# A change to a kernel

A Trainium2 kernel in Tile. Each change is traced through the code before it is run; then its result is given, and at the end why.

## The inputs

From the reference program:

~~~python
D_MODEL = 2048
BATCH = 1
SEQ = 512
DEPTH = 1
CHUNK = 64
D_MIX = D_MODEL
D_A = D_MIX // 2
D_B = D_MIX - D_A
GROUP_DIM = 64
N_GROUPS_A = D_A // GROUP_DIM
N_GROUPS_B = D_B // GROUP_DIM
CONV_A_WIDTH = 3
CONV_B_WIDTH = 31
D_IN = 3 * D_A + 2 * D_B
D_FF = 4 * D_MODEL
EPS = 1e-6
kernel_name = "hybrid_shortconv_conformer_conv_block"
_drawn_inputs = setup_inputs
def setup_inputs(seed: int = 0) -> dict:
    key = jax.random.key(seed)
    ks = jax.random.split(key, 16)
    f32 = jnp.float32
    def normal(k, shape, scale):
        return jax.random.normal(k, shape, f32) * scale
    def gain(k, n):
        return jnp.ones((DEPTH, n), f32) + normal(k, (DEPTH, n), 0.02)
    return {
        "x": normal(ks[0], (BATCH, SEQ, D_MODEL), 1.0),
        "mix_pre_gain": gain(ks[1], D_MODEL),
        "w_in": normal(ks[2], (DEPTH, D_MODEL, D_IN), D_MODEL ** -0.5),
        "conv_a_w": normal(ks[3], (DEPTH, CONV_A_WIDTH, D_A), CONV_A_WIDTH ** -0.5),
        "conv_b_w": normal(ks[4], (DEPTH, CONV_B_WIDTH, D_B), CONV_B_WIDTH ** -0.5),
        "conv_b_bias": normal(ks[5], (DEPTH, D_B), 0.02),
        "ln_b_gain": gain(ks[6], D_B),
        "ln_b_bias": normal(ks[7], (DEPTH, D_B), 0.02),
        "w_out": normal(ks[8], (DEPTH, D_MIX, D_MODEL), D_MIX ** -0.5),
        "mix_post_gain": gain(ks[9], D_MODEL),
        "mlp_pre_gain": gain(ks[10], D_MODEL),
        "w_up": normal(ks[11], (DEPTH, D_MODEL, D_FF), D_MODEL ** -0.5),
        "w_down": normal(ks[12], (DEPTH, D_FF, D_MODEL), D_FF ** -0.5),
        "mlp_post_gain": gain(ks[13], D_MODEL),
    }
def setup_inputs(seed=0):
    import zlib
    import numpy as np
    out = dict(_drawn_inputs(seed))
    spreads = {}
    factors = {'conv_b_bias': 3.24,
     'ln_b_gain': 5.826,
     'ln_b_bias': 7.285,
     'mix_post_gain': 3.732,
     'mlp_pre_gain': 13.362,
     'mlp_post_gain': 17.156}
    for name, (base, spread) in spreads.items():
        noise = np.random.default_rng([zlib.crc32(name.encode()), seed]).standard_normal(out[name].shape)
        drawn = base * np.exp(spread * noise) if base else spread * noise
        out[name] = __import__('jax').numpy.asarray(drawn.astype(out[name].dtype))
    for name, factor in factors.items():
        out[name] = (out[name] * factor).astype(out[name].dtype)
    return out
~~~

## The kernel

This version passes the check below.

~~~python
from collections import deque
from contextlib import ExitStack
import concourse.bass as bass
import concourse.tile as tile
from concourse import mybir
from concourse._compat import with_exitstack
F32 = mybir.dt.float32
F32R = mybir.dt.float32r
AF = mybir.ActivationFunctionType
ALU = mybir.AluOpType
P = 128
S = 512
TOK = S // 2
D = 2048
DA = 1024
FF = 8192
EPS = 1e-6
KT = D // P
HALF = KT // 2
WCOLS = HALF * P
TAPS_A = 3
TAPS_B = 31
NB = DA // P
N_UP = FF // P
CHUNK = HALF
N_CHUNK = N_UP // CHUNK
START = 4
UP_PLAIN = 8
MT_B, MT_C, MT_V, MT_VAL, MT_GATE = (i * NB for i in range(5))
_PAR = {}
_at = 0
for _name, _n in (
    ("mix_pre_gain", KT),
    ("conv_a_w", TAPS_A * NB),
    ("conv_b_w", TAPS_B * NB),
    ("conv_b_bias", NB),
    ("ln_b_gain", NB),
    ("ln_b_bias", NB),
    ("mix_post_gain", KT),
    ("mlp_pre_gain", KT),
    ("mlp_post_gain", KT),
):
    _PAR[_name] = _at
    _at += _n
N_PAR = _at
@with_exitstack
def encoder_block(ctx: ExitStack, tc: tile.TileContext, x, par, w_in, w_out, w_up, w_down, out):
    nc = tc.nc
    pool = lambda name, bufs, **kw: ctx.enter_context(tc.tile_pool(name=name, bufs=bufs, **kw))
    const = pool("const", 1)
    stats = pool("stats", 2)
    tmp = pool("tmp", 9)
    raws = pool("raws", 6)
    slots = pool("slots", 42)
    psum = pool("psum", 7, space=bass.MemoryType.PSUM)
    psum_stat = pool("psum_stat", 1, space=bass.MemoryType.PSUM)
    dram = pool("dram", 1, space=bass.MemoryType.DRAM)
    ctx.enter_context(tc.manual_schedule())
    serial = iter(range(1 << 20))
    new = lambda p, shape, dt, tag: p.tile(shape, dt, name=f"{tag}_{next(serial)}", tag=tag)
    scratch = lambda cols=S: new(tmp, [P, cols], F32, "tmp")
    slot = lambda shape, dt=F32: new(slots, shape, dt, "slot")
    bank = lambda cols=S: new(psum, [P, cols], F32, "bank")
    par_sb = const.tile([P, N_PAR], F32, name="par_sb")
    nc.scalar.dma_start(par_sb[:, :KT], par[:, :KT])
    col = lambda name, i: par_sb[:, _PAR[name] + i : _PAR[name] + i + 1]
    ones = const.tile([P, P], F32, name="ones")
    nc.gpsimd.memset(ones, 1.0)
    eps = const.tile([P, 1], F32, name="eps")
    nc.gpsimd.memset(eps, EPS)
    def split(value, hi, lo, gain=None):
        if gain is None:
            nc.scalar.activation(hi, value, AF.Copy)
            nc.vector.tensor_tensor(lo, value, hi.bitcast(F32), op=ALU.subtract)
        else:
            nc.scalar.activation(hi, value, AF.Copy, scale=gain)
            nc.vector.scalar_tensor_tensor(
                out=lo, in0=value, scalar=gain, in1=hi.bitcast(F32), op0=ALU.mult, op1=ALU.subtract
            )
    def split_pair(value, gain=None):
        t = slot([P, 2, S], F32R)
        split(value, t[:, 0, :], t[:, 1, :], gain)
        return t
    class Stationary:
        def __init__(self):
            self.ahead = 1
            self.sources, self.raw, self.jobs, self.high, self.parts = [], [], [], [], []
            self.taken = 0
        def source(self, ap):
            self.sources.append(ap)
            return len(self.sources) - 1
        def load(self, upto):
            while len(self.raw) < min(upto, len(self.sources)):
                t = new(raws, [P, WCOLS], F32, "raw")
                nc.sync.dma_start(t, self.sources[len(self.raw)])
                self.raw.append(t)
        def get(self, n):
            self.load(n + 1)
            return self.raw[n]
        def pieces(self, count):
            assert not self.raw and not self.parts
            for n in range(count):
                self.raw.append(new(raws, [P, WCOLS], F32, "raw"))
                self.high.append(None)
                self.parts.append((slot([P, WCOLS], F32R), slot([P, WCOLS], F32R)))
            raw, parts = list(self.raw), list(self.parts)
            def load(i):
                c = slice(i * 2 * P, (i + 1) * 2 * P)
                for n in range(count):
                    nc.sync.dma_start(raw[n][:, c], self.sources[n][:, c])
            def cut(i):
                c = slice(i * 2 * P, (i + 1) * 2 * P)
                for n in range(count):
                    split(raw[n][:, c], *(t[:, c] for t in parts[n]))
            return load, cut
        def plain(self, ap):
            n = self.source(ap)
            self.jobs.append((lambda: self.get(n), n + 1))
        def strassen(self, l11, l12, l21, l22):
            n11, n21, n22, n12 = (self.source(a) for a in (l11, l21, l22, l12))
            s = {}
            def add(name, a, b, op=ALU.subtract):
                s[name] = slot([P, WCOLS])
                nc.vector.tensor_tensor(s[name], a, b, op=op)
            def p1():
                return self.get(n11)
            def p6():
                add("s1", self.get(n21), self.get(n22), ALU.add)
                add("s2", s["s1"], self.get(n11))
                return s["s2"]
            def p5():
                return s["s1"]
            def p2():
                return self.get(n12)
            def p7():
                add("s3", self.get(n11), self.get(n21))
                return s["s3"]
            def p4():
                add("s4", self.get(n12), s["s2"])
                return self.get(n22)
            def p3():
                return s["s4"]
            first = n11
            self.jobs += [
                (p1, 0), (p6, 0), (p5, 0), (p2, 0), (p7, first + 2), (p4, first + 4), (p3, first + 4)
            ]
        def prepare(self, upto):
            upto = min(upto, len(self.jobs))
            while len(self.parts) < upto:
                while len(self.high) < min(len(self.parts) + 2, len(self.jobs)):
                    value = self.jobs[len(self.high)][0]()
                    hi = slot([P, WCOLS], F32R)
                    nc.scalar.activation(hi, value, AF.Copy)
                    self.high.append((value, hi))
                value, hi = self.high[len(self.parts)]
                lo = slot([P, WCOLS], F32R)
                nc.vector.tensor_tensor(lo, value, hi.bitcast(F32), op=ALU.subtract)
                done = self.jobs[len(self.parts)][1]
                if done:
                    self.load(done + self.ahead)
                self.parts.append((hi, lo))
        def take(self, n, ahead):
            first = self.taken
            self.taken += n
            self.prepare(self.taken + ahead)
            got = self.parts[first : first + n]
            self.parts[first : first + n] = [None] * n
            return got
    W = Stationary()
    halves = lambda w: [w[:, h * WCOLS : (h + 1) * WCOLS] for h in range(2)]
    def plain_tiles(w, order, group=0):
        for h in range(2):
            for m in order[:group]:
                W.plain(halves(w[m])[h])
        for m in order[group:]:
            for h in halves(w[m]):
                W.plain(h)
    in_plan = [("b", j, m + j) for j in range(NB) for m in (MT_GATE, MT_VAL)]
    in_plan += [("a", j, m + j) for j in range(NB) for m in (MT_C, MT_V, MT_B)]
    plain_tiles(w_in, [m for _, _, m in in_plan], START)
    plain_tiles(w_out, list(range(KT)), START)
    plain_tiles(w_up, list(range(UP_PLAIN)), START)
    for m in range(UP_PLAIN, N_UP, 2):
        W.strassen(*halves(w_up[m]), *halves(w_up[m + 1]))
    for c in range(N_CHUNK - 1):
        for m in range(KT):
            W.plain(w_down[c, m])
    for _ in range(2):
        for m in range(KT):
            W.plain(w_down[N_CHUNK - 1, m])
    def products(ps, blocks, at=None, f=None):
        todo = []
        for (shi, slo), (mhi, mlo) in blocks:
            todo += [(shi, mlo), (slo, mhi)]
        todo += [(shi, mhi) for (shi, _), (mhi, _) in blocks]
        for n, (s, m) in enumerate(todo):
            if n == at:
                f()
            nc.tensor.matmul(ps, s, m, start=n == 0, stop=n == len(todo) - 1)
    def block(part, b):
        return tuple(w[:, b * P : (b + 1) * P] for w in part)
    def both(pair, cols=slice(0, S)):
        return pair[:, 0, cols], pair[:, 1, cols]
    def full_tile(parts, moving):
        ps = bank()
        products(ps, [(block(parts[k // HALF], k % HALF), both(moving[k])) for k in range(KT)])
        return ps
    def together(pss, parts, b, moving, first, last, cols=slice(0, S)):
        mhi, mlo = both(moving, cols)
        for ps, part in zip(pss, parts):
            hi, lo = block(part, b)
            nc.tensor.matmul(ps[:, cols], hi, mlo, start=first, stop=False)
            nc.tensor.matmul(ps[:, cols], lo, mhi, start=False, stop=False)
            nc.tensor.matmul(ps[:, cols], hi, mhi, start=False, stop=last)
    def k_major(n, make_moving, blocks=KT):
        pss = [bank() for _ in range(n)]
        for k in range(blocks):
            b = k % HALF
            if b == 0:
                parts = W.take(n, 0)
            if HALF // 2 <= b and b - HALF // 2 < n:
                W.prepare(W.taken + b - HALF // 2 + 1)
            together(pss, parts, b, make_moving(k), k == 0, k == blocks - 1)
        return pss
    def column_sums(tiles, cols=S):
        ps = new(psum_stat, [P, S], F32, "sums")
        for n, t in enumerate(tiles):
            nc.tensor.matmul(ps[:, :cols], ones, t, start=n == 0, stop=n == len(tiles) - 1)
        return ps[:, :cols]
    def inverse_root(ps, count, cols=S):
        y, v = scratch(cols), scratch(cols)
        nc.scalar.activation(y, ps, AF.Abs_reciprocal_sqrt, scale=1.0 / count, bias=eps)
        nc.vector.tensor_scalar(
            out=v, in0=ps, scalar1=1.0 / count, scalar2=EPS, op0=ALU.mult, op1=ALU.add
        )
        nc.vector.scalar_tensor_tensor(out=v, in0=v, scalar=-0.5, in1=y, op0=ALU.mult, op1=ALU.mult)
        nc.vector.tensor_tensor(v, v, y, op=ALU.mult)
        r = new(stats, [P, cols], F32, "rstd")
        nc.vector.scalar_tensor_tensor(out=r, in0=v, scalar=1.5, in1=y, op0=ALU.add, op1=ALU.mult)
        return r
    class Sum:
        def __init__(self, cols=S):
            self.total, self.cols = None, cols
        def add(self, t):
            if self.total is None:
                self.total = new(stats, [P, self.cols], F32, "sum")
                nc.gpsimd.tensor_copy(self.total, t)
            else:
                nc.gpsimd.tensor_tensor(self.total, self.total, t, op=ALU.add)
        def square(self, t, cols=None):
            sq = scratch(cols or self.cols)
            nc.scalar.activation(sq, t, AF.Square)
            return sq
        def add_square(self, t):
            self.add(self.square(t))
    chains = [deque() for _ in range(3)]
    norm_steps = deque()
    def pump(n):
        while n > 0:
            ready = [c for c in chains if c]
            for c in ready:
                c.popleft()()
            n -= len(ready)
            if not any(chains[:2]) and norm_steps and norm_steps[0][0]:
                cost, f = norm_steps.popleft()
                f()
                n -= cost
            elif not ready:
                return
    def pump_sums():
        if not any(chains[:2]) and norm_steps and not norm_steps[0][0]:
            norm_steps.popleft()[1]()
    xs = {}
    def load_x(upto):
        for k in range(len(xs), min(upto, KT)):
            xs[k] = scratch()
            nc.sync.dma_start(xs[k], x[:, k * S : (k + 1) * S])
    x_sum = Sum()
    load_pieces, cut_pieces = W.pieces(START)
    def mixer_input(k):
        if k % 2 == 0 and k < HALF:
            cut_pieces(k // 2)
        load_x(k + 6)
        t = split_pair(xs[k], col("mix_pre_gain", k))
        x_sum.add_square(xs[k])
        u.append(t)
        return t
    for i in range(HALF // 2):
        load_x(min(2 * i + 1, 5))
        load_pieces(i)
        load_x(min(2 * i + 2, 5))
    nc.scalar.dma_start(par_sb[:, KT:], par[:, KT:])
    W.load(START + 2)
    u = []
    pss = k_major(START, mixer_input)
    W.ahead = 6
    x_sums = column_sums([x_sum.total])
    half_par = const.tile([P, (TAPS_B + 2) * NB], F32, name="half_par")
    half = {}
    for name, at, n in (
        ("conv_b_w", 0, TAPS_B * NB), ("ln_b_gain", TAPS_B * NB, NB), ("ln_b_bias", (TAPS_B + 1) * NB, NB)
    ):
        nc.vector.tensor_scalar(
            out=half_par[:, at : at + n], in0=par_sb[:, _PAR[name] : _PAR[name] + n],
            scalar1=0.5, scalar2=None, op0=ALU.mult,
        )
        half[name] = at
    half_col = lambda name, i: half_par[:, half[name] + i : half[name] + i + 1]
    conv_b, conv_sum = [], Sum()
    norm = {}
    def glu(j, ps_gate, ps_val):
        g = slot([P, TAPS_B - 1 + S])
        nc.gpsimd.memset(g[:, : TAPS_B - 1], 0.0)
        t, v = scratch(), scratch()
        nc.vector.tensor_tensor(t, ps_gate, norm["x"], op=ALU.mult)
        nc.scalar.activation(t, t, AF.Tanh, scale=0.5)
        nc.vector.tensor_tensor(v, ps_val, norm["x"], op=ALU.mult)
        nc.vector.scalar_tensor_tensor(
            out=g[:, TAPS_B - 1 :], in0=t, scalar=1.0, in1=v, op0=ALU.add, op1=ALU.mult
        )
        if j % 2 == 0:
            norm["conv"] = slot([P, 2, S])
        acc = norm["conv"][:, j % 2, :]
        conv_b.append(acc)
        def tap(k):
            w = half_col("conv_b_w", k * NB + j)
            if k == 0:
                nc.vector.tensor_scalar(
                    out=acc, in0=g[:, :S], scalar1=w, scalar2=col("conv_b_bias", j),
                    op0=ALU.mult, op1=ALU.add,
                )
            else:
                nc.vector.scalar_tensor_tensor(
                    out=acc, in0=g[:, k : k + S], scalar=w, in1=acc, op0=ALU.mult, op1=ALU.add
                )
        chains[j % 2].extend((lambda k=k: tap(k)) for k in range(TAPS_B))
        chains[j % 2].append(lambda: conv_sum.add(acc))
    mixed = [None] * KT
    def short_conv(j, ps_c, ps_v, ps_b):
        r = norm["x"]
        c, v, b, t = (scratch() for _ in range(4))
        cv = slot([P, TAPS_A - 1 + S])
        nc.gpsimd.memset(cv[:, : TAPS_A - 1], 0.0)
        for to, ps in ((c, ps_c), (v, ps_v), (b, ps_b)):
            nc.vector.tensor_tensor(to, ps, r, op=ALU.mult)
        def tap(k):
            w = col("conv_a_w", k * NB + j)
            if k == 0:
                nc.vector.tensor_scalar(
                    out=t, in0=cv[:, :S], scalar1=w, scalar2=None, op0=ALU.mult
                )
            else:
                nc.vector.scalar_tensor_tensor(
                    out=t, in0=cv[:, k : k + S], scalar=w, in1=t, op0=ALU.mult, op1=ALU.add
                )
        def finish():
            mixed[j] = split_pair(b)
        chains[2].append(lambda: nc.vector.tensor_tensor(cv[:, TAPS_A - 1 :], c, v, op=ALU.mult))
        chains[2].extend((lambda k=k: tap(k)) for k in range(TAPS_A))
        chains[2].append(lambda: nc.vector.tensor_tensor(b, b, t, op=ALU.mult))
        chains[2].append(finish)
    ln_sum = Sum()
    def ln_mean():
        norm["mean"] = column_sums([conv_sum.total])
    def ln_center(j):
        t = conv_b[j]
        nc.vector.scalar_tensor_tensor(
            out=t, in0=norm["mean"], scalar=-1.0 / DA, in1=t, op0=ALU.mult, op1=ALU.add
        )
        ln_sum.add_square(t)
    def ln_var():
        norm["var"] = column_sums([ln_sum.total])
    def ln_root():
        norm["ln"] = inverse_root(norm["var"], DA)
    scaled = {}
    def ln_scale(j, stage):
        t = conv_b[j]
        if stage == 0:
            nc.vector.tensor_tensor(t, t, norm["ln"], op=ALU.mult)
            nc.scalar.activation(
                t, t, AF.Identity, scale=half_col("ln_b_gain", j), bias=half_col("ln_b_bias", j)
            )
            scaled[j] = scratch()
            nc.scalar.activation(scaled[j], t, AF.Tanh)
        elif stage == 1:
            nc.vector.scalar_tensor_tensor(
                out=t, in0=scaled[j], scalar=1.0, in1=t, op0=ALU.add, op1=ALU.mult
            )
        else:
            mixed[NB + j] = split_pair(t)
    def layer_norm():
        norm_steps.append((0, ln_mean))
        norm_steps.extend((1, lambda j=j: ln_center(j)) for j in range(NB))
        norm_steps.append((0, ln_var))
        norm_steps.append((5, ln_root))
        for i in range(NB + 2):
            for stage in range(3):
                if 0 <= i - stage < NB:
                    norm_steps.append((1, lambda j=i - stage, stage=stage: ln_scale(j, stage)))
    def x_norm():
        norm["x"] = inverse_root(x_sums, D)
    held = {"a": [], "b": []}
    evacuate = [x_norm] + [
        lambda j=j: glu(j, pss[2 * j], pss[2 * j + 1]) for j in range(START // 2)
    ]
    for kind, j, m in in_plan[START:]:
        parts = W.take(2, 2)
        for f in evacuate:
            f()
        evacuate = []
        pump_sums()
        ps = full_tile(parts, u)
        held[kind].append(ps)
        if len(held[kind]) == (2 if kind == "b" else 3):
            evacuate.append(
                lambda f=glu if kind == "b" else short_conv, j=j, a=held[kind]: f(j, *a)
            )
            held[kind] = []
            if kind == "b" and j == NB - 1:
                evacuate.append(layer_norm)
        pump(10)
    last_short = evacuate
    o, o_sum = [None] * KT, Sum()
    def keep_output(m, ps):
        if m % 2 == 0:
            norm["o"] = slot([P, 2, S])
        o[m] = norm["o"][:, m % 2, :]
        nc.scalar.activation(o[m], ps, AF.Copy)
        sq = o_sum.square(ps)
        if m < KT - 1:
            o_sum.add(sq)
        return sq
    def mixed_input(k):
        if k == 0:
            for f in last_short:
                f()
        while mixed[k] is None:
            pump(1)
        return mixed[k]
    lower, upper = slice(0, TOK), slice(TOK, S)
    pss = k_major(START, mixed_input)
    evacuate = [lambda m=m, ps=ps: keep_output(m, ps) for m, ps in enumerate(pss)]
    for m in range(START, KT - 2):
        parts = W.take(2, 2)
        for f in evacuate:
            f()
        ps = full_tile(parts, mixed)
        evacuate = [lambda m=m, ps=ps: keep_output(m, ps)]
    h_dram = dram.tile([P, KT * S], F32, name="h_dram")
    h_sum = Sum()
    xr, rstd_o, mlp_in = [], {}, {}
    def load_xr(k):
        while len(xr) <= min(k // 2, HALF - 1):
            t, n = slot([P, 2, S]), 2 * len(xr)
            nc.sync.dma_start(t, x[:, n * S : (n + 2) * S].rearrange("p (a b) -> p a b", a=2))
            xr.append(t)
    def half_tile(m, cols, **hook):
        ps = bank(TOK)
        n = (m - (KT - 2)) * 2
        products(
            ps,
            [(block(parts[n + k // HALF], k % HALF), both(mixed[k], cols)) for k in range(KT)],
            **hook,
        )
        return ps
    def half_sums(pss, cols):
        squares = [o_sum.square(ps, TOK) for ps in pss]
        rstd_o[cols.start] = column_sums([o_sum.total[:, cols]] + squares, TOK)
    def half_norm(pss, cols):
        for m, ps in zip((KT - 2, KT - 1), pss):
            nc.scalar.activation(o[m][:, cols], ps, AF.Copy)
        rstd_o[cols.start] = inverse_root(rstd_o[cols.start], D, TOK)
    def residual(k, cols):
        h, t = xr[k // 2][:, k % 2, cols], o[k][:, cols]
        if cols.stop - cols.start == S:
            for c in (lower, upper):
                nc.vector.tensor_tensor(t[:, c], t[:, c], rstd_o[c.start], op=ALU.mult)
        else:
            nc.vector.tensor_tensor(t, t, rstd_o[cols.start], op=ALU.mult)
        nc.vector.scalar_tensor_tensor(
            out=h, in0=t, scalar=col("mix_post_gain", k), in1=h, op0=ALU.mult, op1=ALU.add
        )
    def mlp_split(k, cols):
        if k not in mlp_in:
            mlp_in[k] = slot([P, 2, S], F32R)
        h = xr[k // 2][:, k % 2, :]
        split(h[:, cols], *both(mlp_in[k], cols), col("mlp_pre_gain", k))
    def keep_h(k):
        h = xr[k // 2][:, k % 2, :]
        nc.scalar.dma_start(h_dram[:, k * S : (k + 1) * S], h)
        nc.scalar.activation(o[k], h, AF.Copy, scale=col("mlp_pre_gain", k))
        h_sum.add_square(h)
    parts = W.take(4, 0)
    for f in evacuate:
        f()
    norm["o"] = slot([P, 2, S])
    o[KT - 2], o[KT - 1] = (norm["o"][:, n, :] for n in range(2))
    load_xr(3)
    first = [half_tile(m, lower) for m in (KT - 2, KT - 1)]
    second = [half_tile(KT - 2, upper, at=16, f=lambda: half_sums(first, lower))]
    half_norm(first, lower)
    W.prepare(W.taken + START)
    second.append(half_tile(KT - 1, upper))
    HEAD = 4
    parts = W.take(START, 0)
    pss = [bank() for _ in range(START)]
    residual(0, lower)
    for k in range(HEAD):
        if k + 1 < HEAD:
            residual(k + 1, lower)
        mlp_split(k, lower)
        together(pss, parts, k, mlp_in[k], k == 0, False, lower)
        if k == 0:
            half_sums(second, upper)
    half_norm(second, upper)
    residual(0, upper)
    for k in range(HEAD):
        residual(k + 1, upper if k + 1 < HEAD else slice(0, S))
        mlp_split(k, upper)
        together(pss, parts, k, mlp_in[k], False, False, upper)
        load_xr(k + 5)
    for k in range(HEAD):
        keep_h(k)
    for k in range(HEAD, KT):
        b = k % HALF
        if b == 0:
            parts = W.take(START, 0)
        if HALF // 2 <= b and b - HALF // 2 < START:
            W.prepare(W.taken + b - HALF // 2 + 1)
        load_xr(k + 5)
        if k + 1 < KT:
            residual(k + 1, slice(0, S))
        mlp_split(k, slice(0, S))
        together(pss, parts, b, mlp_in[k], False, k == KT - 1)
        keep_h(k)
    z_dram = dram.tile([P, N_UP * S], F32, name="z_dram")
    def relu_squared(m, value, out):
        nc.scalar.activation(out, value, AF.Relu)
        nc.scalar.activation(out, out, AF.Square)
        nc.scalar.dma_start(z_dram[:, m * S : (m + 1) * S], out)
    def h_norm():
        r = inverse_root(column_sums([h_sum.total]), D)
        nc.vector.tensor_tensor(r, r, r, op=ALU.mult)
        norm["h squared"] = r
    add = lambda out, a, b, op=ALU.add: nc.vector.tensor_tensor(out, a, b, op=op)
    t12, t3, t4 = [], [], []
    def right_sums(i):
        even, odd = o[2 * i], o[2 * i + 1]
        if i % 2 == 0:
            t3.append(slot([P, 4, TOK], F32R))
        if i % 4 == 0:
            t4.append(slot([P, 4, TOK]))
        s12, s3 = scratch(), scratch(TOK)
        add(s12[:, lower], even[:, upper], even[:, lower], ALU.subtract)
        add(s12[:, upper], odd[:, upper], s12[:, lower], ALU.subtract)
        add(s3, odd[:, upper], even[:, upper], ALU.subtract)
        add(t4[i // 4][:, i % 4, :], s12[:, upper], odd[:, lower], ALU.subtract)
        t12.append(split_pair(s12))
        split(s3, t3[i // 2][:, i % 2 * 2, :], t3[i // 2][:, i % 2 * 2 + 1, :])
    def last_right_sum(i):
        split(t4[i // 4][:, i % 4, :], *both(mlp_in[2 * i], upper))
    right_factor = {
        "r11": lambda i: both(mlp_in[2 * i], lower),
        "r21": lambda i: both(mlp_in[2 * i + 1], lower),
        "r22": lambda i: both(mlp_in[2 * i + 1], upper),
        "t1": lambda i: both(t12[i], lower),
        "t2": lambda i: both(t12[i], upper),
        "t3": lambda i: (t3[i // 2][:, i % 2 * 2, :], t3[i // 2][:, i % 2 * 2 + 1, :]),
        "t4": lambda i: both(mlp_in[2 * i], upper),
    }
    pending = deque()
    def run_pending():
        while pending:
            pending.popleft()()
    late = [h_norm] + [lambda m=m, ps=ps: relu_squared(m, ps, scratch()) for m, ps in enumerate(pss)]
    for m in range(START, UP_PLAIN):
        parts = W.take(2, 2)
        run_pending()
        ps = full_tile(parts, mlp_in)
        pending.extend(late)
        late = []
        pending.append(lambda m=m, ps=ps: relu_squared(m, ps, scratch()))
        n = HALF // (UP_PLAIN - START)
        for i in range((m - START) * n, (m - START + 1) * n):
            right_sums(i)
    late_sums = deque(range(HALF))
    def product(name):
        (part,) = W.take(1, 3)
        run_pending()
        for _ in range(2):
            if late_sums:
                last_right_sum(late_sums.popleft())
        ps = bank(TOK)
        products(ps, [(block(part, i), right_factor[name](i)) for i in range(HALF)])
        return ps
    def evacuate(f, *args):
        pending.append(lambda: f(*args))
    for m in range(UP_PLAIN, N_UP, 2):
        c1, c2 = scratch(), scratch()
        p1, u = scratch(TOK), scratch(TOK)
        evacuate(nc.scalar.activation, p1, product("r11"), AF.Copy)
        evacuate(add, u, p1, product("t2"))
        p5 = product("t1")
        evacuate(add, c1[:, upper], u, p5)
        evacuate(add, c1[:, lower], p1, product("r21"))
        evacuate(add, u, u, product("t3"))
        evacuate(add, c2[:, upper], u, p5)
        evacuate(add, c2[:, lower], u, product("t4"), ALU.subtract)
        evacuate(relu_squared, m + 1, c2, c2)
        evacuate(add, c1[:, upper], c1[:, upper], product("r22"))
        evacuate(relu_squared, m, c1, c1)
    acc = []
    z, z_raw = {}, {}
    def load_z(k):
        z_raw[k] = scratch()
        nc.sync.dma_start(z_raw[k], z_dram[:, k * S : (k + 1) * S])
    def scale_z(k):
        add(z_raw[k], z_raw[k], norm["h squared"], ALU.mult)
    def split_z(k):
        z[k] = split_pair(z_raw.pop(k))
    def accumulate(c, m, ps, cols):
        if c == 0:
            if m % 2 == 0:
                norm["acc"] = slot([P, 2, S])
            acc.append(norm["acc"][:, m % 2, :])
            nc.scalar.activation(acc[m], ps, AF.Copy)
        else:
            add(acc[m][:, cols], acc[m][:, cols], ps)
    def down_tile(c, m, cols=slice(0, S)):
        (part,) = W.take(1, 3)
        run_pending()
        ps = bank(cols.stop - cols.start)
        products(ps, [(block(part, i), both(z[c * CHUNK + i], cols)) for i in range(CHUNK)])
        pending.append(lambda: accumulate(c, m, ps, cols))
    z_steps = deque()
    def prepare_z(c):
        for i in range(CHUNK + 4):
            for f, behind in ((load_z, 0), (scale_z, 2), (split_z, 4)):
                if 0 <= i - behind < CHUNK:
                    z_steps.append(lambda f=f, k=c * CHUNK + i - behind: f(k))
    def z_step(n):
        while n > 0 and z_steps:
            z_steps.popleft()()
            n -= 1
    def first_z(k):
        while k not in z:
            z_step(1)
        z_step(3)
        return z[k]
    prepare_z(0)
    pending.append(lambda: z_step(8))
    run_pending()
    for m, ps in enumerate(k_major(START, first_z, CHUNK)):
        pending.append(lambda m=m, ps=ps: accumulate(0, m, ps, slice(0, S)))
    for c in range(N_CHUNK - 1):
        prepare_z(c + 1)
        for m in range(START if c == 0 else 0, KT):
            down_tile(c, m)
            z_step(-(-len(z_steps) // (KT - m)))
    h_back = {}
    def finish(cols, z_sum, last_sq):
        r = inverse_root(column_sums([z_sum.total, last_sq], TOK), D, TOK)
        for m in range(KT):
            def one(m=m):
                t, h = acc[m][:, cols], h_back[m]
                add(t, t, r, ALU.mult)
                nc.vector.scalar_tensor_tensor(
                    out=h[:, cols], in0=t, scalar=col("mlp_post_gain", m), in1=h[:, cols],
                    op0=ALU.mult, op1=ALU.add,
                )
                nc.sync.dma_start(out[:, m * S + cols.start : m * S + cols.stop], h[:, cols])
            yield one
    todo = deque()
    for n, cols in enumerate((lower, upper)):
        z_sum = Sum(TOK)
        for m in range(KT):
            down_tile(N_CHUNK - 1, m, cols)
            if n == 0:
                if m % 2 == 0:
                    pair = slot([P, 2, S])
                    nc.sync.dma_start(
                        pair, h_dram[:, m * S : (m + 2) * S].rearrange("p (a b) -> p a b", a=2)
                    )
                h_back[m] = pair[:, m % 2, :]
            if m < KT - 1:
                pending.append(lambda m=m, s=z_sum, cols=cols: s.add_square(acc[m][:, cols]))
            if todo and m > 0:
                pending.append(todo.popleft())
        run_pending()
        sq = z_sum.square(acc[KT - 1][:, cols])
        steps = finish(cols, z_sum, sq)
        todo.extend(steps)
        if n == 1:
            while todo:
                todo.popleft()()
def _blocks(w, k_order):
    k, m = w.shape
    w = w.reshape(k // P, P, m // P, P)[k_order]
    return w.transpose(2, 1, 0, 3).reshape(m // P, P, len(k_order) * P)
def _channels(v):
    return v.reshape(-1, P).T
def kernel(**inputs):
    import numpy as np
    import concourse.bacc as bacc
    from concourse.bass_utils import run_bass_kernel_spmd
    a = {k: np.asarray(v) for k, v in inputs.items()}
    natural = list(range(KT))
    even_odd = natural[0::2] + natural[1::2]
    w_up, w_down = a["w_up"][0], a["w_down"][0]
    arrays = {
        "x_in": a["x"][0].T.reshape(KT, P, S).transpose(1, 0, 2).reshape(P, KT * S),
        "par_in": np.concatenate([_channels(a[name][0]) for name in _PAR], axis=1),
        "w_in_in": _blocks(a["w_in"][0], natural),
        "w_out_in": _blocks(a["w_out"][0], natural),
        "w_up_in": np.concatenate(
            [
                _blocks(w_up[:, : UP_PLAIN * P], natural),
                _blocks(w_up[:, UP_PLAIN * P :], even_odd),
            ]
        ),
        "w_down_in": np.stack(
            [
                _blocks(w_down, list(range(c * CHUNK, (c + 1) * CHUNK)))
                for c in range(N_CHUNK)
            ]
        ),
    }
    arrays = {k: np.ascontiguousarray(v) for k, v in arrays.items()}
    nc = bacc.Bacc("TRN2", target_bir_lowering=False, num_devices=1, dynamic_dma_scratch_size=1024)
    args = [nc.dram_tensor(k, v.shape, F32, kind="ExternalInput").ap() for k, v in arrays.items()]
    args.append(nc.dram_tensor("h_out", (P, KT * S), F32, kind="ExternalOutput").ap())
    with tile.TileContext(nc) as tc:
        encoder_block(tc, *args)
    r = run_bass_kernel_spmd(nc, [arrays], core_ids=[0])
    got = r.results[0]["h_out"]
    return got.reshape(P, KT, S).transpose(2, 1, 0).reshape(1, S, D)
~~~

## The check

Each version is built for the chip and then run in the instruction-level simulator with its race detector on. The run must end, and the outputs must be finite and agree with the reference within bounds. A version can fail by a data race, a semaphore race, a deadlock, NaN or inf, wrong values, a read of memory that it has not written, or a refusal by the build. The simulator fills memory that was never written with NaN and refuses most reads of bytes that still belong to an earlier tile. Tile gives a tile its slot at its first write; tiles of one tag take their slots in the order in which the code first writes them, while other ready work may be reordered; a deadlock over slots is found when the kernel is built.

## Change 1, to the kernel above

~~~diff
--- before.py
+++ after.py
@@ -490,18 +490,17 @@
         nc.scalar.dma_start(h_dram[:, k * S : (k + 1) * S], h)
         nc.scalar.activation(o[k], h, AF.Copy, scale=col("mlp_pre_gain", k))
         h_sum.add_square(h)
-    parts = W.take(4, 0)
+    parts = W.take(4, START)
     for f in evacuate:
         f()
     norm["o"] = slot([P, 2, S])
     o[KT - 2], o[KT - 1] = (norm["o"][:, n, :] for n in range(2))
-    load_xr(3)
+    load_xr(5)
     first = [half_tile(m, lower) for m in (KT - 2, KT - 1)]
     second = [half_tile(KT - 2, upper, at=16, f=lambda: half_sums(first, lower))]
     half_norm(first, lower)
-    W.prepare(W.taken + START)
     second.append(half_tile(KT - 1, upper))
-    HEAD = 4
+    HEAD = 6
     parts = W.take(START, 0)
     pss = [bank() for _ in range(START)]
     residual(0, lower)
@@ -518,20 +517,20 @@
         residual(k + 1, upper if k + 1 < HEAD else slice(0, S))
         mlp_split(k, upper)
         together(pss, parts, k, mlp_in[k], False, False, upper)
-        load_xr(k + 5)
-    for k in range(HEAD):
-        keep_h(k)
+        load_xr(k + HEAD + 1)
     for k in range(HEAD, KT):
         b = k % HALF
         if b == 0:
             parts = W.take(START, 0)
         if HALF // 2 <= b and b - HALF // 2 < START:
             W.prepare(W.taken + b - HALF // 2 + 1)
-        load_xr(k + 5)
+        load_xr(k + 6)
         if k + 1 < KT:
             residual(k + 1, slice(0, S))
         mlp_split(k, slice(0, S))
         together(pss, parts, b, mlp_in[k], False, k == KT - 1)
+        keep_h(k - HEAD)
+    for k in range(KT - HEAD, KT):
         keep_h(k)
     z_dram = dram.tile([P, N_UP * S], F32, name="z_dram")
     def relu_squared(m, value, out):
~~~

### Trace

**Step 1. The diff, hunk by hunk.**
- `W.take(4, START)` replaces `W.take(4, 0)`, and `W.prepare(W.taken + START)` after `half_norm(first, lower)` goes. This touches tag "slot" (42 buffers) and tag "raw".
- `load_xr(3)` becomes `load_xr(5)`: two `xr` tiles become three, tag "slot", sync DMA.
- `HEAD` goes from 4 to 6: six half-column steps in PSUM tiles `pss`.
- `load_xr(k + HEAD + 1)` in the upper loop and `load_xr(k + 6)` in the main loop.
- `keep_h` for the head leaves its own loop. `keep_h(k - HEAD)` runs at the end of each main trip, and the last six follow the loop.

**Step 2. Are all indices written before use?** `load_xr(5)` runs until `len(xr)` is 3, so k = 0..5 exist. The lower loop calls `residual` up to 5. In the upper loop k=0 ends with `load_xr(7)`, giving four tiles, and k=5 calls `residual(6)`, which needs `xr[3]`. At k=5 `load_xr(12)` makes seven tiles. At k=8 `load_xr(14)` makes eight. Trip k=14 calls `residual(15)`, which needs `xr[7]`. Every index is present.

**Step 3. Is each k kept exactly once?** The main loop k=6..15 gives `keep_h(0)`..`keep_h(9)`; the tail gives 10..15. The sum is complete. `keep_h(k)` overwrites `o[k]`, whose old value was last read by `residual(k)`, earlier in the code. Values hold.

**Step 4. Accumulation groups.** `together(..., k == 0, False, lower)` has start only at k=0. The upper half uses `first=False` throughout. The k=0 start clears the written bits of the whole 2 KiB bank in all quadrants, so the first upper matmul overwrites and later ones add. Stop is at k=15. Raising `HEAD` to 6 keeps this: k=0..5 in halves, 6..15 in full. `b` is 6 and 7 at k=6, 7, with `parts` from the take before the head, and k=8 takes again.

**Step 5. Preparation with b=4,5 now inside the head.** At k=6 the call is `W.prepare(W.taken + 3)`, making three jobs at once; k=7 makes the fourth. The take at k=8 finds all four. Nothing is missed.

**Step 6. Slots at the early take.** All "slot" tiles are at most 4 KiB. Before half tiles 14 and 15, `mixed` holds 16 and `o` holds 7 pairs. `take(4, START)` holds 8 parts, 16 slots, plus the one `hi` that `len(self.parts) + 2` runs ahead: 17. The sum is 40. Three `xr` tiles make 43, over 42. Can the third DMA be served? It waits on the sync queue. The matmuls of `first` and of `second[0]` read only `mixed` and parts, and `half_sums` needs only `o_sum.total`, `ones`, tmp and PSUM tiles. After `second[0]` the four slots of parts 0 and 1 are free. The third `xr` gets one, and `norm["o"]`, first written in `half_norm`, gets another: 43 - 4 + 1 = 40. This wait has an independent releaser on PE, so it ends.

**Step 7. Slots in the main loop, before the change.** At old k=15 the weights hold 17 (4 taken, 4 prepared, one `hi`), `mlp_in` 16, `o` 8 pairs. `keep_h(13)` is done, so only `xr[7]` remains: 42. The passing code exactly fills the pool there.

**Step 8. The same loop after the change.** An `xr` pair stays live until `keep_h` of its odd member.
- k=6: weights 8 + 7 = 15, `mlp_in` 7, `o` 8, `xr` 7, total 37.
- k=7: 17 + 8 + 8 + 7 = 40; then `keep_h(1)` frees pair 0.
- k=8: weights 9, `mlp_in` 9, `o` 8, `xr` 7, total 33.
- k=12: weights 11, `mlp_in` 13, `o` 8, `xr` 5 (pairs 3..7), total 37.
- k=13: 13 + 14 + 8 + 5 = 40; `keep_h(7)` frees pair 3.
- k=14: 15 + 15 + 8 + 4 = 42, full. `keep_h(8)` frees nothing, as pair 4 needs 9.
- k=15: `W.prepare(W.taken + 4)` asks for one more `hi` and one more `lo`, and `mlp_split(15)` for `mlp_in[15]`: 45.

**Step 9. Who can release a slot for that `hi` at k=15?** The eight slots of taken parts are read by `together` at k=15, which needs `mlp_in[15]`, a later tile of the same tag. The prepared parts, `mlp_in[0..14]` and the eight `o` pairs are read in the up-projection. Beside pair 7, which `mlp_split(15)` with its later tile `mlp_in[15]` still reads, only `xr` pairs 4, 5 and 6 remain, released by `keep_h(9)`, `keep_h(11)` and `keep_h(13)`. Those stand after the blocked write, and all three start with work on ScalarE: `nc.scalar.dma_start(h_dram...)`, `nc.scalar.activation(o[k], h, ...)` and the square. The blocked write is `nc.scalar.activation(hi, value, AF.Copy)`, also on ScalarE. The Trainium skill's PSUM page states that the ScalarE queue is strict FIFO. If the code order becomes ScalarE's order, the write waits for `xr[4]`, and `keep_h(9)` waits behind the write.

**Step 10. May the builder move `keep_h(9)` ahead?** Its data are ready: `residual(9)` is long past. Generic reordering of ready work would let `keep_h(9)`..`keep_h(13)` pass and free three slots, exactly enough for 45. Against it stands `ctx.enter_context(tc.manual_schedule())`: the name says that the kernel's own order is kept, but its body is not printed. Unlike step 6, where the release sits on another engine, this one sits behind the waiter on its own engine.

**Step 11. Remaining places.** `h_dram` is read far later through tracked tiles. Tmp use per `keep_h` is one square. PSUM banks: four `pss` and the two `second` tiles fit in seven, as before. Raw loads only move earlier, and `self.ahead` bounds the load count as before. No new operand kind appears.

**Step 12. Weighing.** Values, indices and PSUM groups hold. The one fault is the pool: 45 live tiles against 42 at k=15, with the release behind the waiting ScalarE write. It is a cycle if the manual schedule keeps engine order, and it would be found at build. The forecast is a slot deadlock, with a remainder for a builder that hoists `keep_h`.

Verdict before the run: it deadlocks (chance of passing: 27 in 100).

### Result

The version deadlocked.

~~~text
DeadlockException: Deadlock detected!
Tile raw_668_4965 (needed by I-4966, InstDMACopy from kernel.py::95) is waiting for a slot of tag 'raw' of pool 'raws' (bufs=6); all of that tag's slots are held by raw_630_4719, raw_633_4725, raw_639_4755, raw_653_4878, raw_658_4907, raw_663_4936.
Tile slot_666_4961 (needed by I-4962, InstActivation from kernel.py::153) is waiting for a slot of tag 'slot' of pool 'slots' (bufs=42); all of that tag's slots are held by slot_487_3558, slot_491_3568, slot_501_3638, slot_518_3769, slot_535_3900, slot_552_4031, slot_569_4162, slot_587_4247, slot_591_4257, slot_609_4486, slot_613_4511, slot_614_4528, slot_615_4545, slot_616_4562, slot_617_4577, slot_622_4638, slot_623_4672, slot_624_4707, slot_625_4709, slot_626_4711, slot_628_4715, slot_629_4717, slot_631_4721, slot_632_4723, slot_634_4730, slot_637_4751, slot_638_4753, slot_640_4760, slot_64 [cut]
If the tiles on a line above must be live at the same time, raise bufs= for their tag or give some of them another tag.
  line 731, in kernel: with tile.TileContext(nc) as tc:
~~~

## Trying a fix

Steps 8 and 9 found this. slot_666_4961, needed by I-4962, is the ScalarE `hi` at k=15; its 42 holders (printed list cut) include xr pairs 4 to 7 by count. raw_668_4965 waits behind it. `keep_h(k - HEAD)` lags; pairs 4, 5, 6 must be released earlier.

~~~diff
--- before.py
+++ after.py
@@ -530,7 +530,6 @@
         mlp_split(k, slice(0, S))
         together(pss, parts, b, mlp_in[k], False, k == KT - 1)
-        keep_h(k - HEAD)
-    for k in range(KT - HEAD, KT):
-        keep_h(k)
+        for n in range(min(2 * (k - HEAD), k), min(2 * (k + 1 - HEAD), k + 1)):
+            keep_h(n)
     z_dram = dram.tile([P, N_UP * S], F32, name="z_dram")
     def relu_squared(m, value, out):
~~~

Trips 6 to 11 keep two tiles each and trips 12 to 15 one each, covering 0 to 15 once. Live slots before the end of a trip are at most 39 at k=7, 37 at k=13, 39 at k=14 and 17 + 16 + 8 + 1 = 42 at k=15, as in the passing kernel. The early take and `HEAD = 6` stay. The pool is exactly full at k=15, and a later fault may have been hidden, though the code after the loop starts from the old state. Chance of passing: 89 in 100.

The patched version passed the check.

The pass confirms that draining the `keep_h` lag cures the slot cycle for the check; the patched version was not run on a chip. It does not prove the early take or `HEAD = 6` alone, as no run tested either apart. The constant lag of six is given up: it shrinks trip by trip, and from k=11 on each trip ends with its own k kept. The pool has no spare slot at k=15, and the code shows no other place to mend.

## Why change 1 failed

The deciding rule is the pool's 42 buffers together with code order: once the pool is full, a write can take a slot only when the last use of an earlier holder can come before it. The 42 comes from `slots = pool("slots", 42)`; the order is likely fixed by `manual_schedule()`, whose body is not printed. Before the change each main trip kept its own k, so only `xr[7]` remained live at k=15.

On a chip. The build stops while the instructions are being ordered, so no program exists and nothing reaches a chip.

The trace in hindsight. Steps 8 and 9 decided it, and the recount agrees. Step 11 is false in "Raw loads only move earlier": the preparations formerly made at k=4 and k=5 now run at k=6 inside `W.prepare(W.taken + 3)`, so their loads come later in the loop; this is harmless to the finding. Step 10 rested on the unprinted body of `manual_schedule()`; the result settles that doubt for this build, since `keep_h(9)` was not hoisted. Step 6's wait for a third `xr` tile is left in the patched version, and the build accepts it.

To carry over. When a change delays the last use of pooled tiles, recount the live slots at every trip, above all where the pool was already full. Where the count exceeds the pool, check that the next release does not stand behind the write that waits for it, either in the order of one engine or through work on another engine that depends on that write.
